# A change to a kernel

A Trainium2 kernel in Tile for eight cores. Each change is traced through the code before it is run; then its result is given, and at the end why.

## The inputs

From the reference program:

~~~python
D_MODEL = 1024
BATCH = 1
SEQ = 1024
DEPTH = 1
CTX_LEN = 256
GRID_W = 64
HEAD_DIM = 64
BRANCH_WIDTH = 512
N_BRANCH = 3
A_HEADS = 8
A_KV_HEADS = 2
WINDOW = 128
B_HEADS = 8
B_KV_HEADS = 2
C_HEADS = 4
C_DK = 128
C_DV = 128
CHUNK = 64
BLOCK = 128
D_FF = 2816
CONV_W = 3
ROPE_THETA = 10000.0
AXIS_ROPE_DIM = HEAD_DIM // 2
N_MOD = 6
EPS = 1e-6
NEG_BIG = -1e30
PROJ_SIZES = (A_HEADS * HEAD_DIM, A_KV_HEADS * HEAD_DIM, A_KV_HEADS * HEAD_DIM,
              B_HEADS * HEAD_DIM, B_KV_HEADS * HEAD_DIM, B_KV_HEADS * HEAD_DIM,
              C_HEADS * C_DK, C_HEADS * C_DK, C_HEADS * C_DK, C_HEADS * C_DV, C_HEADS * C_DV,
              N_BRANCH * D_MODEL)
PROJ_WIDTH = sum(PROJ_SIZES)
kernel_name = 'hybrid_gated_swa_axial_hgrn2_dit'
_drawn_inputs = setup_float32
def setup_float32(seed: int = 0) -> dict:
    key = jax.random.key(0)
    ks = jax.random.split(key, 22)
    nrm = lambda k, shape, s: jax.random.normal(k, shape, jnp.float32) * s
    L = DEPTH
    return {
        'x': nrm(ks[0], (BATCH, SEQ, D_MODEL), 1.0),
        'c': nrm(ks[1], (BATCH, D_MODEL), 1.0),
        'ctx': nrm(ks[2], (BATCH, CTX_LEN, D_MODEL), 1.0),
        'c_ctx': nrm(ks[3], (D_MODEL,), 1.0),
        'w_mod': nrm(ks[4], (L, D_MODEL, N_MOD * D_MODEL), 0.5 * D_MODEL ** -0.5),
        'b_mod': nrm(ks[5], (L, N_MOD * D_MODEL), 0.02),
        'norm_mix': 1.0 + nrm(ks[6], (L, D_MODEL), 0.05),
        'norm_ffn': 1.0 + nrm(ks[7], (L, D_MODEL), 0.05),
        'w_in': nrm(ks[8], (L, D_MODEL, PROJ_WIDTH), D_MODEL ** -0.5),
        'sink_a': nrm(ks[9], (L, A_HEADS), 0.5),
        'qn_b': 1.0 + nrm(ks[10], (L, HEAD_DIM), 0.05),
        'kn_b': 1.0 + nrm(ks[11], (L, HEAD_DIM), 0.05),
        'lb_fwd': nrm(ks[12], (L, C_HEADS * C_DK), 1.0),
        'lb_bwd': nrm(ks[13], (L, C_HEADS * C_DK), 1.0),
        'gn_c': 1.0 + nrm(ks[14], (L, C_DV), 0.05),
        'w_branch': nrm(ks[15], (L, N_BRANCH, BRANCH_WIDTH, D_MODEL), BRANCH_WIDTH ** -0.5),
        'w_out': nrm(ks[16], (L, D_MODEL, D_MODEL), D_MODEL ** -0.5),
        'w_up': nrm(ks[17], (L, D_MODEL, 2 * D_FF), D_MODEL ** -0.5),
        'w_dw': nrm(ks[18], (L, CONV_W, 2 * D_FF), CONV_W ** -0.5),
        'b_dw': nrm(ks[19], (L, 2 * D_FF), 0.02),
        'w_down': nrm(ks[20], (L, D_FF, D_MODEL), D_FF ** -0.5),
        'norm_final': 1.0 + nrm(ks[21], (D_MODEL,), 0.05),
    }
def setup_float32(seed=0):
    import zlib
    import numpy as np
    out = dict(_drawn_inputs(seed))
    spreads = {}
    factors = {'ctx': 4.834,
     'b_mod': 2.888,
     'norm_mix': 6.753,
     'norm_ffn': 3.6,
     'sink_a': 8.0,
     'qn_b': 8.0,
     'kn_b': 8.0,
     'gn_c': 8.0,
     'b_dw': 22.115}
    for name, (base, spread) in spreads.items():
        noise = np.random.default_rng([zlib.crc32(name.encode()), seed]).standard_normal(out[name].shape)
        drawn = base * np.exp(spread * noise) if base else spread * noise
        out[name] = jnp.asarray(drawn.astype(out[name].dtype))
    for name, factor in factors.items():
        out[name] = (out[name] * factor).astype(out[name].dtype)
    return out
def setup_inputs():
    return {k: jnp.asarray(v).astype(jnp.bfloat16) for k, v in setup_float32(0).items()}
~~~

## The kernel

This version passes the check below. Parts that the changes do not touch are left out, as marked.

~~~python
import numpy as np
import ml_dtypes
from concourse import mybir
import concourse.bass as bass
BF = mybir.dt.bfloat16
F32 = mybir.dt.float32
I32 = mybir.dt.int32
U8 = mybir.dt.uint8
AF = mybir.ActivationFunctionType
OP = mybir.AluOpType
AX = mybir.AxisListType
G8 = [list(range(8))]
EPS = 1e-6
def input_shard_spec():
    ax = ("core_a", "core_b", "hbm")
    return {"x": (None, ax, None), "ctx": (None, ax, None)}
def _tables():
    p = np.arange(128)
    ident = (p[:, None] == p[None, :]).astype(np.float32)
    anti = (p[:, None] + p[None, :] == 127).astype(np.float32)
    ones = np.ones((128, 128), np.float32)
    cbf = np.concatenate([ident, anti, ones], 1).astype(ml_dtypes.bfloat16)
    j, t = p[:, None] % 32, np.arange(32)[None, :]
    lv = [(j == t).astype(np.float32)]
    B = 1
# ... lines 26 to 45 left out
def kernel(tc, ins, outs):
    from contextlib import ExitStack
    with ExitStack() as es:
        _body(tc, ins, outs, es)
def _body(tc, ins, outs, es):
    nc = tc.nc
    V, A, T, P, SP = nc.vector, nc.scalar, nc.tensor, nc.gpsimd, nc.sync
    act, tt, ts, stt = A.activation, V.tensor_tensor, V.tensor_scalar, V.scalar_tensor_tensor
    strict = [True]
    def pin(i):
        return tc.keep_in_program_order(i) if strict[0] else i
    def ptt(*a):
        return tc.keep_in_program_order(P.tensor_tensor(*a))
    def mm(*a, **k):
        return pin(T.matmul(*a, **k))
    def tr(*a):
        return pin(T.transpose(*a))
    def run(g, n=None):
        while n is None or n > 0:
            if next(g, 0) == 0:
                return
            n = None if n is None else n - 1
    cbf_np, masks_np, rope_np, am_np, one_np = _tables()
# ... lines 69 to 72 left out
    d_am = nc.inline_tensor(am_np, name="d_am")
    cp = es.enter_context(tc.sbuf_pool(name="cp", bufs=1))
    wp = es.enter_context(tc.sbuf_pool(name="wp", bufs=8))
    tp = es.enter_context(tc.sbuf_pool(name="tp", bufs=2))
    ps = es.enter_context(tc.psum_pool(name="ps", bufs=4))
    pa = es.enter_context(tc.psum_pool(name="pa", bufs=2))
    def pst(shape, dt=F32):
        return ps.tile(shape, dt, name="mm")
    def psh(shape, dt=F32):
        return pa.tile(shape, dt, name="hg")
    slots = {"every": "s0", "KT": "s0", "Fl": "s18", "E": "s19", "mr": "s17", "Sall": "s3",
             "xm": "s18", "dSl": "s19", "tg": "s5", "Rm": "s17", "pay": "s5", "mgb": "s6", "qf": "s6", "mT": "s7", "kh2": "s7", "qhp": "s3", "mg": "s3",
             "h2": "s8", "kh0": "s8", "h2T": "s9", "sc": "s9", "kls": "s11", "xh": "s10", "ch": "s11", "kh1": "s11", "ob": "s11",
             "osend": "s12", "payc": "s12", "orecv": "s15", "Sb": "s14", "gc": "s13", "kl": "s15", "qT0": "s10", "cx": "s16", "qT1": "s16", "xo": "s3"}
    def sb(shape, dt, name):
        return cp.tile(shape, dt, name=name, tag="t" + slots.get(name, "_" + name))
# ... lines 89 to 91 left out
    cbf = sb([128, 384], BF, "cbf")
    ident, anti, ones = cbf[:, 0:128], cbf[:, 128:256], cbf[:, 256:384]
    def rowload(eng, i, nm, n):
        src = ins[nm][:] if nm == "c_ctx" else ins[nm][0]
        eng.dma_start(out=rows[i:i + n], in_=src.rearrange("(a b) -> a b", b=128))
    A.dma_start(out=xt[:], in_=ins["x"][0])
    rowload(A, 0, "c", 8)
# ... lines 99 to 108 left out
    def wload(parts, shape=(128, 8, 512)):
        w = wp.tile(list(shape), BF, name="w")
        for o, i in parts:
            dst = o(w)
            h = max(1, dst.shape[1] // 2)
            for lo, hi in ((0, h), (h, dst.shape[1])) if dst.shape[1] > 1 and len(parts) == 1 else ((0, dst.shape[1]),):
                ins_ = SP.dma_start(out=dst[:, lo:hi], in_=i[:, lo:hi])
                loads.append(ins_)
                if len(loads) > 3:
                    tc.add_manual_dep(ins_.ins, loads[-4].ins.name, mybir.DependencyInfo(mybir.DependencyClass.Sync, mybir.DependencyReason.DATA), reason="pace")
                if small and len(loads) > 3:
                    small.pop(0)()
        return w
    rope = sb([128, 128], F32, "rope")
    masks = sb([128, 112], U8, "masks")
# ... lines 124 to 129 left out
    KT = sb([128, 10, 4, 192], BF, "KT")
    kcl = sb([128, 4, 8, 32], BF, "kcl")
    KAl = sb([128, 2, 3, 128], BF, "KAl")
    def later(out, in_):
        small.append(lambda: SP.dma_start(out=out, in_=in_))
    later(rope[:], d_rope[bass.ds(pid_sp, 1)].rearrange("a p f -> (a p) f"))
    later(qkn[:, 0], ins["qn_b"][0:1].broadcast_to([128, 64]))
    later(qkn[:, 1], ins["kn_b"][0:1].broadcast_to([128, 64]))
    later(gnr[:], ins["gn_c"][0:1].broadcast_to([128, 128]))
    later(masks[:], d_masks[:, :])
    later(sink[:], ins["sink_a"][0:1].broadcast_to([128, 8]))
    later(am[:], d_am[bass.ds(pid_sp, 1)].rearrange("a p f -> (a p) f"))
    for g in (2, 3):
        later(KT[64:128, 1:9, g, 0:128], d_one[:, 0:1024].rearrange("p (r k) -> p r k", r=8))
    later(kcl[64:128].rearrange("p a r b -> p (a r b)"), d_one[:, 0:1024])
    later(KAl[64:128].rearrange("p a r b -> p (a r b)"), d_one[:, 0:768])
    for i in range(4):
        src = ins["w_dw"][0, i] if i < 3 else ins["b_dw"][0]
        later(dwr[i // 2][(i % 2) * 44:(i % 2) * 44 + 44], src.rearrange("(a b) -> a b", b=128))
    later(gfin[:], ins["norm_final"][:].unsqueeze(0).broadcast_to([128, 1024]))
    wmod = ins["w_mod"][0].rearrange("(k p) n -> p k n", p=128)
    w_in = ins["w_in"][0].rearrange("(k p) n -> p k n", p=128)
    def win(c0):
        return wload([(lambda w: w[:], w_in[:, :, c0:c0 + 512])])
    wm01 = wload([(lambda w: w[:, :, 0:256], wmod[:, :, bass.ds(pid_sp * 256, 256)])])
    wcf, wcb, wcq, wci = win(2048), win(2560), win(1536), win(3072)
    wkv = wload([(lambda w: w[:, :, 0:256], w_in[:, :, 512:768]), (lambda w: w[:, :, 256:512], w_in[:, :, 1280:1536])])
    waq, wbq = win(0), win(768)
    wcg = win(3584)
    wgt = [win(4096 + 512 * i) for i in range(6)]
    wm25 = wload([(lambda w: w[:], wmod[:, :, bass.ds(pid_sp * 512 + 2048, 512)])])
    while small:
        small.pop(0)()
    VV = sb([128, 10, 4, 65], BF, "VV")
    for s in (0, 9):
        P.memset(KT[0:64, s], 0.0)
        P.memset(VV[:, s], 0.0)
    Vp = sb([128, 4, 65], BF, "Vp")
    P.memset(Vp[:], 1.0)
    rp = pst([128, 80], BF)
    tr(rp[:], rows[0:80], ident[0:80, 0:80])
    vecT = sb([128, 80], F32, "vecT")
    V.tensor_copy(vecT[:], rp[:])
    th0 = sb([128, 16], F32, "th0")
    act(th0[:], vecT[:, 0:16], AF.Tanh, scale=0.5)
    scf = sb([128, 16], F32, "scf")
    stt(scf[:], th0[:], 1.0, vecT[:, 0:16], OP.add, OP.mult)
    scT = sb([128, 2, 8], BF, "scT")
    ts(scT[:].rearrange("p a b -> p (a b)"), scf[:], 0.5, None, OP.mult)
    def rstd_of(ss, n, name, np_=None, w=None):
        np_, w = np_ or ss.shape[0], w or ss.shape[1]
        def t_(sfx, dt=F32):
            return tp.tile([128, w], dt, name="r%d%s" % (w, sfx))[0:np_]
        ss = ss[0:np_, 0:w]
        v, sh, y = t_("v"), t_("s", I32), t_("y")
        ts(v, ss, 1.0 / n, EPS, OP.mult, OP.add)
        ts(sh, v.bitcast(I32), 1, None, OP.logical_shift_right)
        ts(y.bitcast(I32), sh, -1, 0x5F3759DF, OP.mult, OP.add)
        h = t_("h")
        ts(h, v, -0.5, None, OP.mult)
        for it in range(2):
            u, y2 = t_("u"), t_("y")
            if w == 1:
                stt(u, y, y, h, OP.mult, OP.mult)
# ... lines 194 to 197 left out
            y = y2
        return y
    mp = pst([128, 2, 2])
    for i in range(2):
# ... lines 202 to 205 left out
    mod_g = sb([128, 8, 4], F32, "mod_g")
    def gather(dst, src, pat, **kw):
        pairs = [(dst, src)] if not isinstance(dst, list) else list(zip(dst, src))
        with tc.collective(replica_groups=G8, shared_outs=[d for d, _ in pairs], sems=len(pairs)) as cc:
            ns = [cc.remote_dma_broadcast_einops(d, s, remote_sem=r, **{kw.get("kind", "repeat"): pat}) for (d, s), r in zip(pairs, cc.sems)]
            for (d, s), r, n in zip(pairs, cc.sems, ns):
                cc.wait_inc(r, n, acquire=[d])
# ... lines 213 to 225 left out
    for k in range(8):
        tr(xp[:, k], xh[:, k * 128:(k + 1) * 128], ident)
    cpp = pst([128, 8, 32], BF)
    for k in range(8):
        tr(cpp[:, k], ch[:, k * 128:(k + 1) * 128], ident[0:32, 0:32])
    mods = sb([128, 16, 2], F32, "mods")
    tt(mods[:], mod_g[:].rearrange("p r (i c) -> p (r i) c", c=2), vecT[:, 32:48].unsqueeze(2).broadcast_to([128, 16, 2]), OP.add)
    s1 = sb([128, 8, 2], F32, "s1")
    stt(s1[:], mods[:, 8:16], 1.0, vecT[:, 16:24].unsqueeze(2).broadcast_to([128, 8, 2]), OP.add, OP.mult)
    hT = sb([128, 8, 160], BF, "hT")
    for k in range(8):
        if k % 2:
            act(hT[:, k, 0:128], xp[:, k], AF.Identity, bias=mods[:, k, 0:1], scale=s1[:, k, 0:1])
            act(hT[:, k, 128:160], cpp[:, k], AF.Identity, bias=mods[:, k, 1:2], scale=s1[:, k, 1:2])
        else:
            ts(hT[:, k, 0:128], xp[:, k], s1[:, k, 0:1], mods[:, k, 0:1], OP.mult, OP.add)
            ts(hT[:, k, 128:160], cpp[:, k], s1[:, k, 1:2], mods[:, k, 1:2], OP.mult, OP.add)
    payt = sb([128, 8, 288], F32, "pay")
    pay = payt[:].bitcast(BF)
    payc = sb([32, 8, 128], BF, "payc")
    def fview(t, d):
        return payt[:, d, 64:224]
    for dr, w in ((0, wcf), (1, wcb)):
        for h in range(4):
            z = pst([128, 160])
            for k in range(8):
                mm(z[:], lhsT=w[:, k, h * 128:(h + 1) * 128], rhs=hT[:, k, :], start=k == 0, stop=k == 7)
            th = tp.tile([128, 160], F32, name="thf")
            act(th[:], z[:], AF.Tanh, scale=0.5)
            f = fview(pay, 2 * h + dr)
            if dr == 0:
                P.tensor_scalar(f, th[:], 0.5, 0.5, OP.mult, OP.add)
            else:
                P.tensor_scalar(f[:, 0:128], th[:, 0:128][:, ::-1], 0.5, 0.5, OP.mult, OP.add)
                P.tensor_scalar(f[:, 128:160], th[:, 128:160][:, ::-1], 0.5, 0.5, OP.mult, OP.add)
    for h in range(4):
# ... lines 262 to 264 left out
        th = tp.tile([128, 160], F32, name="thf")
# ... lines 266 to 276 left out
    act(pay2[:, :, 1, 448:576], z[:].rearrange("p (h e) -> p h e", h=4), AF.Copy)
    z = pst([128, 512])
    for k in range(8):
        mm(z[0:32], lhsT=hT[:, k, 128:160], rhs=wci[:, k, :], start=k == 0, stop=k == 7)
    act(payc2[:, :, 0], z[0:32].rearrange("p (h e) -> p h e", h=4), AF.Copy, scale=0.5)
    z = pst([128, 512])
    mm(z[0:32], lhsT=anti[0:32, 96:128], rhs=payc2[:, :, 0], start=True, stop=True)
    act(payc2[:, :, 1], z[0:32].rearrange("p (h e) -> p h e", h=4), AF.Copy)
    Rmt = sb([128, 8, 288], F32, "Rm")
    Rm = Rmt[:].bitcast(BF)
    Rc = sb([32, 8, 128], BF, "Rc")
    gather([Rmt[:], Rc[:]], [payt[:], payc[:]], "R p S f -> S p R f", kind="rearrange")
    qTs = [sb([128, 8, 128], BF, "qT%d" % br) for br in range(2)]
    for q_ in qTs:
        P.memset(q_[64:128], 0.0)
    zqs = []
    def qproj(w):
        z = pst([128, 512])
        for k in range(8):
            mm(z[:], lhsT=hT[:, k, 0:128], rhs=w[:, k, :], start=k == 0, stop=k == 7)
        zqs.append(z)
    def qfin(br):
        z = zqs[br]
        qn = tp.tile([128, 512], F32, name="qn", bufs=1)
        if br == 0:
            act(qn[:], z[:], AF.Copy)
        else:
            r = rms64(z[:], 8, 128, "q")
            tt(qn[:].rearrange("p (h d) -> p h d", h=8), z[:].rearrange("p (h d) -> p h d", h=8), r.unsqueeze(2).broadcast_to([128, 8, 64]), OP.mult)
        qb = tp.tile([128, 8, 64], BF, name="qb")
        do_rope(qb[:], qn[:].rearrange("p (h d) -> p h d", h=8), tq[:, br], 8, ptt)
        return qb
    def qtrans(br, qb):
        qp = pst([64, 8, 128], BF)
        for h in range(8):
            tr(qp[:, h], qb[:, h], ident)
        act(qTs[br][0:64], qp[:], AF.Copy)
    qproj(waq)
    kvp = pst([128, 512])
    for k in range(8):
        mm(kvp[:], lhsT=hT[:, k, 0:128], rhs=wkv[:, k, :], start=k == 0, stop=k == 7)
    kvc = pst([128, 512])
    for k in range(8):
        mm(kvc[0:32], lhsT=hT[:, k, 128:160], rhs=wkv[:, k, :], start=k == 0, stop=k == 7)
    kvv = kvp[:].rearrange("p (b s g d) -> p b s g d", b=2, s=2, g=2)
    cvv = kvc[0:32].rearrange("p (b s g d) -> p b s g d", b=2, s=2, g=2)
    Vpv = Vp[:].rearrange("p (b g) d -> p b g d", b=2)
    for b in range(2):
        act(Vpv[:, b, :, 0:64], kvv[:, b, 1], AF.Copy)
    cosd, sind = rope[:, 0:64], rope[:, 64:128]
    tq = sb([128, 2, 2, 64], F32, "tq")
    tk = sb([128, 2, 2, 64], F32, "tk")
    P.tensor_scalar(tq[:, 0].rearrange("p a b -> p (a b)"), rope[:], 0.125, None, OP.mult)
    P.tensor_copy(tk[:, 0].rearrange("p a b -> p (a b)"), rope[:])
    for t_, i in ((tq, 0), (tk, 1)):
        sw = qkn[:, i].rearrange("p (a b) -> p a b", b=2)[:, :, ::-1]
        P.tensor_tensor(t_[:, 1, 0], t_[:, 0, 0], qkn[:, i], OP.mult)
        P.tensor_tensor(t_[:, 1, 1].rearrange("p (a b) -> p a b", b=2), t_[:, 0, 1].rearrange("p (a b) -> p a b", b=2), sw, OP.mult)
    def rms64(src, n, np_, name):
        sq = tp.tile([128, 512], F32, name="sq", bufs=1)
        act(sq[0:np_, 0:n * 64], src, AF.Square)
        ss = tp.tile([128, 8], F32, name="ss8")
        V.reduce_sum(ss[0:np_, 0:n], sq[0:np_, 0:n * 64].rearrange("p (a b) -> p a b", b=64), axis=AX.X)
        return rstd_of(ss, 64, name, np_, n)
    def do_rope(out, src, tab, n, tt=tt):
        a = tp.tile([128, 512], F32, name="rpa", bufs=1)
        b = tp.tile([128, 512], F32, name="rpb", bufs=1)
        sw = src.rearrange("p h (a b) -> p h a b", b=2)[:, :, :, ::-1]
        a_ = a[:, 0:n * 64].rearrange("p (h d) -> p h d", h=n)
        b_ = b[:, 0:n * 64].rearrange("p (h d) -> p h d", h=n)
        tt(a_, src, tab[:, 0].unsqueeze(1).broadcast_to([128, n, 64]), OP.mult)
        for hh in range(0, n, 8):
            pass
        tt(b_.rearrange("p h (a b) -> p h a b", b=2), sw, tab[:, 1].rearrange("p (a b) -> p a b", b=2).unsqueeze(1).broadcast_to([128, n, 32, 2]), OP.mult)
        tt(out, a_, b_, OP.add)
    ssk = sb([128, 4], F32, "ssk")
    P.memset(ssk[:], 1.0)
    kk = sb([128, 4, 64], BF, "kk")
    kc = sb([32, 8, 64], BF, "kc")
    ka = tp.tile([128, 512], F32, name="qn", bufs=1)
    act(ka[:, 0:128], kvp[:, 0:128], AF.Copy)
    do_rope(kk[:, 0:2], ka[:, 0:128].rearrange("p (h d) -> p h d", h=2), tk[:, 0], 2)
    sq = tp.tile([128, 512], F32, name="sq", bufs=1)
    act(sq[:, 0:128], kvp[:, 256:384], AF.Square)
# ... lines 361 to 364 left out
    kn = tp.tile([128, 512], F32, name="qn", bufs=1)
    tt(kn[:, 0:128].rearrange("p (h d) -> p h d", h=2), kvv[:, 1, 0], r[:, 0:2].unsqueeze(2).broadcast_to([128, 2, 64]), OP.mult)
    do_rope(kk[:, 2:4], kn[:, 0:128].rearrange("p (h d) -> p h d", h=2), tk[:, 1], 2)
    act(kc[:, 0:2], cvv[:, 0, 0], AF.Copy)
    act(kc[:, 4:6], cvv[:, 0, 1], AF.Copy)
    act(kc[:, 6:8], cvv[:, 1, 1], AF.Copy)
    kcn = tp.tile([128, 512], F32, name="qn", bufs=1)
    kcn_ = kcn[0:32, 0:128].rearrange("p (h d) -> p h d", h=2)
    tt(kcn_, cvv[:, 1, 0], r[0:32, 2:4].unsqueeze(2).broadcast_to([32, 2, 64]), OP.mult)
    tt(kc[:, 2:4], kcn_, qkn[0:32, 1].unsqueeze(1).broadcast_to([32, 2, 64]), OP.mult)
    qproj(wbq)
    Kp = sb([64, 4, 192], BF, "Kp")
    kt = pst([64, 4, 128], BF)
    for i in range(4):
        tr(kt[:, i], kk[:, i], ident)
    act(Kp[:, :, 0:128], kt[:], AF.Copy)
    kt = pst([64, 8, 32], BF)
    for i in range(8):
        tr(kt[:, i], kc[:, i], ident[0:32, 0:32])
    act(Kp[:, :, 128:160], kt[:, 0:4], AF.Copy)
    act(Kp[:, :, 160:192], kt[:, 4:8], AF.Copy)
    gather([KT[0:64, 1:9].rearrange("p r a b -> p r (a b)"), VV[:, 1:9].rearrange("p r a b -> p r (a b)")],
           [Kp[:].rearrange("p a b -> p (a b)"), Vp[:].rearrange("p a b -> p (a b)")], "R p f -> S p R f")
    qa = qfin(0)
    qb_ = qfin(1)
    gc = sb([128, 512], F32, "gc")
    tg = sb([128, 6, 512], BF, "tg")
    gch = sb([128, 128], F32, "gch")
    P.tensor_scalar(gch[:], gnr[:], 0.5, None, OP.mult)
    def gate(i):
        w = wcg if i < 0 else wgt[i]
        z = pst([128, 512])
        for k in range(8):
            mm(z[:], lhsT=hT[:, k, 0:128], rhs=w[:, k, :], start=k == 0, stop=k == 7)
        if i >= 0:
            act(tg[:, i], z[:], AF.Tanh, scale=0.5)
            return
        th = tp.tile([128, 512], F32, name="sq", bufs=1)
        act(th[:], z[:], AF.Tanh, scale=0.5)
        stt(gc[:], th[:], 1.0, z[:], OP.add, OP.mult)
        gcv = gc[:].rearrange("p (h e) -> p h e", h=4)
        tt(gcv, gcv, gch[:].unsqueeze(1).broadcast_to([128, 4, 128]), OP.mult)
    Fl = sb([128, 8, 128], F32, "Fl")
    E = sb([128, 8, 128], F32, "E")
    P.memset(E[:], 1.0)
    ftc = sb([128, 8, 32], F32, "ftc")
    P.memset(ftc[:, :, 31], 0.0)
    one31 = sb([128, 8, 32], F32, "one31")
    P.memset(one31[:], 0.0)
    P.memset(one31[:, :, 31], 1.0)
    sct = sb([128, 8, 32], BF, "sct")
    P.memset(sct[:], 0.0)
    sc = sb([128, 8, 128], BF, "sc")
    P.memset(sc[:], 0.0)
    qhp = sb([128, 4, 8, 64], BF, "qhp")
    kh = [sb([128, 8, 128], BF, "kh%d" % i) for i in range(3)]
    for t_ in kh:
        P.memset(t_[:], 0.0)
    Rf = Rmt[:, :, 64:224]
    qv = Rm[:, :, 0:128]
    vv = Rm[:, :, 448:576]
    kl = sb([128, 8, 128], BF, "kl")
    kcx = sb([128, 8, 32], BF, "kcx")
    act(kl[:], Rf[:, :, 0:128], AF.Copy, scale=-1.0, bias=1.0)
    act(kcx[:], Rf[:, :, 128:160], AF.Copy, scale=-1.0, bias=1.0)
    dirv = V.snap(pid_v % 2)
    order = [V.snap(dirv * (7 - 2 * i) + i) for i in range(8)]
    def block_level(idx, kx, qx):
        n = 16 if idx else 32
        z = psh([128, 8, n])
        for s in range(8):
            for b in range(4):
                c = slice(32 * b, 32 * b + 32)
                mm(z[c, s], lhsT=kx[:, s, c], rhs=qx[:, s, n * b:n * b + n], start=True, stop=True, tile_position=(0, 32 * b))
        if idx == 0:
            V.copy_predicated(sct[:], masks[:, 0:32].unsqueeze(1).broadcast_to([128, 8, 32]), z[:])
        else:
            b_ = 16 // (1 << (idx - 1))
            r = "p s (b t) -> p s b t"
            mk = masks[:, 16 + 16 * idx:32 + 16 * idx].rearrange("p (b t) -> p b t", b=b_).unsqueeze(1).broadcast_to([128, 8, b_, 16 // b_])
            V.copy_predicated(sct[:].rearrange("p s (b h t) -> p s b h t", b=b_, h=2)[:, :, :, 1], mk, z[:].rearrange(r, b=b_))
    osend = sb([128, 8, 128], BF, "osend")
    def core_gen():
        block_level(0, kl[:], qv)
        B = 1
        li = 1
        while B < 128:
            nb = 128 // (2 * B)
            def v5(t_):
                return t_.rearrange("p s (b h t) -> p s b h t", b=nb, h=2)
            q_, k_ = qhp[:, li % 4], kh[li % 3][:]
            fsrc = Rf[:, :, 0:128] if B == 1 else Fl[:]
            tt(q_.rearrange("p s (b t) -> p s b t", b=nb), v5(qv)[:, :, :, 1], v5(fsrc)[:, :, :, 1], OP.mult)
            if B == 1:
                k_ = kl[:]
            else:
                ptt(v5(k_)[:, :, :, 0], v5(kl[:])[:, :, :, 0], v5(E[:])[:, :, :, 0], OP.mult)
            if B < 32:
                block_level(li, k_, q_)
            elif B == 32:
                z = psh([128, 8, 32])
                for s in range(8):
                    for b in (0, 64):
                        mm(z[b:b + 32, s], lhsT=k_[:, s, b:b + 32], rhs=q_[:, s, b // 2:b // 2 + 32], start=True, stop=True, tile_position=(0, b))
                for b in (0, 64):
                    act(sc[b:b + 32, :, b + 32:b + 64], z[b:b + 32], AF.Copy)
            else:
                z = psh([64, 8, 64])
                for s in range(8):
                    mm(z[:, s], lhsT=k_[:, s, 0:64], rhs=q_[:, s], start=True, stop=True)
                act(sc[0:64, :, 64:128], z[:], AF.Copy)
            f4 = Fl[:].rearrange("p s (b h t) -> p (s b) h t", b=nb, h=2)
            e4 = E[:].rearrange("p s (b h t) -> p (s b) h t", b=nb, h=2)
            m = 8 * nb
            if B == 1:
                act(v5(E[:])[:, :, :, 0], v5(fsrc)[:, :, :, 1], AF.Copy)
                act(v5(Fl[:])[:, :, :, 0], v5(fsrc)[:, :, :, 0], AF.Copy)
                tt(v5(Fl[:])[:, :, :, 1], v5(fsrc)[:, :, :, 0], v5(fsrc)[:, :, :, 1], OP.mult)
            else:
                tt(e4[:, :, 0], e4[:, :, 0], f4[:, :, 1, B - 1:B].broadcast_to([128, m, B]), OP.mult)
                tt(f4[:, :, 1], f4[:, :, 1], f4[:, :, 0, B - 1:B].broadcast_to([128, m, B]), OP.mult)
            if B == 1:
                act(ftc[:, :, 0:31], Rf[:, :, 129:160], AF.Copy)
                Ec = sb([128, 8, 32], F32, "Ec")
                V.tensor_tensor_scan(Ec[:].rearrange("p a b -> p (a b)")[:, ::-1], ftc[:].rearrange("p a b -> p (a b)")[:, ::-1],
                                     one31[:].rearrange("p a b -> p (a b)")[:, ::-1], 0.0, OP.mult, OP.add)
                Fc = sb([128, 8], F32, "Fc")
                tt(Fc[:], Ec[:, :, 0], Rf[:, :, 128], OP.mult)
                Gc = sb([128, 8], F32, "Gc")
                V.memset(Gc[:], 1.0)
                for i in range(6, -1, -1):
                    d, d1 = order[i], order[i + 1]
                    tt(Gc[:, bass.ds(d, 1)], Gc[:, bass.ds(d1, 1)], Fc[:, bass.ds(d1, 1)], OP.mult)
                tt(Ec[:], Ec[:], Gc[:].unsqueeze(2).broadcast_to([128, 8, 32]), OP.mult)
                ktc = sb([128, 8, 32], BF, "ktc")
                tt(ktc[:], kcx[:], Ec[:], OP.mult)
                kp_ = psh([32, 8, 128], BF)
                for s in range(8):
                    tr(kp_[:, s], ktc[:, s], ident)
                kcs = sb([32, 8, 128], BF, "kcs")
                act(kcs[:], kp_[:], AF.Copy)
                z = psh([128, 128])
                for s in range(8):
                    mm(z[:], lhsT=kcs[:, s], rhs=Rc[:, s], start=s == 0, stop=s == 7)
                S0 = sb([128, 128], F32, "S0")
                act(S0[:], z[:], AF.Copy)
            yield li
            B *= 2
            li += 1
        for b in range(4):
            c = slice(32 * b, 32 * b + 32)
            act(sc[c, :, c], sct[c], AF.Copy)
        q_, k_ = sb([128, 8, 128], BF, "qf"), kh[li % 3]
        tt(k_[:], kl[:], E[:], OP.mult)
        ptt(q_[:], qv, Fl[:], OP.mult)
        kp_ = psh([128, 8, 128], BF)
        for s in range(8):
            tr(kp_[:, s], k_[:, s], ident)
        yield 8
        kls = sb([128, 8, 128], BF, "kls")
        act(kls[:], kp_[:], AF.Copy)
        dSl = sb([128, 8, 128], F32, "dSl")
        for hf in range(2):
            z = psh([128, 4, 128])
            for s in range(4):
                mm(z[:, s], lhsT=kls[:, hf * 4 + s], rhs=vv[:, hf * 4 + s], start=True, stop=True)
            act(dSl[:, hf * 4:hf * 4 + 4], z[:], AF.Copy)
        yield 9
        Sall = sb([128, 8, 128], F32, "Sall")
        V.tensor_copy(Sall[:, bass.ds(order[0], 1)], S0[:].unsqueeze(1))
        for i in range(7):
            d, d1 = order[i], order[i + 1]
            stt(Sall[:, bass.ds(d1, 1)].rearrange("p a b -> p (a b)"), Sall[:, bass.ds(d, 1)].rearrange("p a b -> p (a b)"),
                Fl[:, bass.ds(d, 1), 127:128].rearrange("p a b -> p (a b)"), dSl[:, bass.ds(d, 1)].rearrange("p a b -> p (a b)"), OP.mult, OP.add)
        Sb = sb([128, 8, 128], BF, "Sb")
        act(Sb[:, 0:4], Sall[:, 0:4], AF.Copy)
        V.tensor_copy(Sb[:, 4:8], Sall[:, 4:8])
        for hf in range(2):
            z = psh([128, 4, 128])
            for s in range(4):
                sl = hf * 4 + s
                mm(z[:, s], lhsT=sc[:, sl], rhs=vv[:, sl], start=True, stop=False)
                mm(z[:, s], lhsT=q_[:, sl], rhs=Sb[:, sl], start=False, stop=True)
            act(osend[:, hf * 4:hf * 4 + 4], z[:], AF.Copy)
# ... lines 549 to 552 left out
    def attn_v():
        vps = pst([128, 2, 4, 64], BF)
        vct = sb([64, 4, 8, 32], BF, "vct")
        act(vct[:], KT[0:64, 1:9, :, 160:192].rearrange("p r a b -> p a r b"), AF.Copy)
        for j in range(2):
            for i in range(4):
                tr(vps[:, j, i], vct[:, i, 4 * j:4 * j + 4].rearrange("p a b -> p (a b)"), ident[0:64, 0:64])
        act(Vc[:, :, :, 0:64], vps[:], AF.Copy)
        act(kcl[0:64], KT[0:64, 1:9, :, 128:160].rearrange("p r a b -> p a r b"), AF.Copy)
    nms = {}
    def s_gen(br, g):
        qT = qTs[br]
        hs = range(4 * g, 4 * g + 4)
        mx = sb([128, 3, 4], F32, "mx%d%d" % (br, g))
        for i, h in enumerate(hs):
            if i % 2 == 0:
                zc = psh([128, 2, 256])
            mm(zc[:, i % 2], lhsT=qT[:, h], rhs=kcl[:, 2 * br + g].rearrange("p a b -> p (a b)"), start=True, stop=True)
            if i % 2:
                V.reduce_max(mx[:, 0, i - 1:i + 1], zc[:], axis=AX.X)
                yield 1
        for i, h in enumerate(hs):
            if br == 0:
                z = psh([128, 384])
                mm(z[:], lhsT=qT[:, h], rhs=KAl[:, g].rearrange("p a b -> p (a b)"), start=True, stop=False)
                mm(z[:, 0:128], lhsT=ident, rhs=am[:, 0:128], start=False, stop=False)
                mm(z[:, 256:384], lhsT=ident, rhs=am[:, 256:384], start=False, stop=True)
                V.reduce_max(mx[:, 1, i:i + 1], z[:], axis=AX.X)
                yield 1
            else:
                for j in range(2):
                    z = psh([128, 512])
                    mm(z[:].rearrange("p (a b) -> p a b", a=4), lhsT=qT[:, h], rhs=KT[:, 1 + 4 * j:5 + 4 * j, 2 + g, 0:128], start=True, stop=True)
                    V.reduce_max(mx[:, 1 + j, i:i + 1], z[:], axis=AX.X)
                    if j == 0 or i < 3:
                        yield 1
        m = sb([128, 4], F32, "m%d%d" % (br, g))
        tt(m[:], mx[:, 0], mx[:, 1], OP.max)
        if br == 0:
            tt(m[:], m[:], sink[:, 4 * g:4 * g + 4], OP.max)
        else:
            tt(m[:], m[:], mx[:, 2], OP.max)
        nm = sb([128, 4], BF, "nm%d%d" % (br, g))
        ts(nm[:], m[:], -1.0, None, OP.mult)
        nms[br, g] = nm
    def x_gen(br, g):
        qT, nm = qTs[br], nms[br, g]
        zr = pst([128, 4, 128])
        for i in range(4):
            mm(zr[:, i], lhsT=nm[:, i:i + 1].broadcast_to([128, 128]), rhs=ident, start=True, stop=True)
        act(qT[64:65, 4 * g:4 * g + 4], zr[64:65], AF.Copy)
        if br == 0:
            es0 = sb([128, 4], F32, "es%d" % g)
            tt(es0[:], nm[:], sink[:, 4 * g:4 * g + 4], OP.add)
            act(esk[:, 4 * g:4 * g + 4], es0[:], AF.Exp)
        y = pa.tile([128, 4, 65], F32, name="acc")
        chunks = [(kcl[:, 2 * br + g, 4 * j:4 * j + 4].rearrange("p a b -> p (a b)"), Vc[:, j, 2 * br + g], None) for j in range(2)]
        if br == 0:
            chunks += [(KAl[:, g, j], VAl[:, j, g], None if j == 1 else am[:, j * 128:(j + 1) * 128]) for j in range(3)]
        else:
            chunks += [(KT[:, 1 + j, 2 + g, 0:128], VV[:, 1 + j, 2 + g], None) for j in range(8)]
        n = len(chunks)
        yield 1
        zs = []
        def scores(c):
            kx, vx, mk = chunks[c]
            z = pst([128, 4, 128])
            mm(z[:], lhsT=kx, rhs=qT[:, 4 * g:4 * g + 4], start=True, stop=mk is None)
            if mk is not None:
                mm(z[:], lhsT=mk, rhs=ident.unsqueeze(1).broadcast_to([128, 4, 128]), start=False, stop=True)
            pt = tp.tile([128, 4, 128], BF, name="pt", bufs=3)
            act(pt[:], z[:], AF.Exp)
            zs.append(pt)
        scores(0)
        scores(1)
        for c in range(n):
            yield 1
            if c + 2 < n:
                scores(c + 2)
            for i in range(4):
                mm(y[:, i], lhsT=zs[c][:, i], rhs=chunks[c][1], start=(c == 0 and i == 0), stop=(c == n - 1 and i == 3), skip_group_check=True)
        den = tp.tile([128, 4], F32, name="den")
        if br == 0:
            tt(den[:], y[:, :, 64], esk[:, 4 * g:4 * g + 4], OP.add)
        else:
            V.tensor_copy(den[:], y[:, :, 64])
        rin = tp.tile([128, 4], F32, name="rin")
        V.reciprocal(rin[:], den[:])
        tt(yall[br][:, g * 256:(g + 1) * 256].rearrange("p (h d) -> p h d", h=4), y[:, :, 0:64], rin[:].unsqueeze(2).broadcast_to([128, 4, 64]), OP.mult)
    hc = core_gen()
    run(hc, 4)
    gate(-1)
    qtrans(0, qa)
    run(hc, 1)
    qtrans(1, qb_)
    run(hc, 1)
    gate(0)
    attn_v()
    run(hc, 1)
    gate(1)
    run(hc, 1)
    s0 = s_gen(1, 0)
    run(s0, 2)
    gate(2)
    run(hc, 1)
    run(s0, 2)
    gate(3)
    run(hc)
    orecv = sb([128, 8, 128], BF, "orecv")
    gather(orecv[:], osend[:], "R p S f -> S p R f", kind="rearrange")
    run(s0, 3)
    gate(4)
    run(s0)
    s1 = s_gen(1, 1)
    run(s1, 3)
    gate(5)
    x0 = x_gen(1, 0)
    for i in range(11):
        run(x0, 1)
        if i < 7:
            run(s1, 1)
    run(s1)
    run(x0)
    VAl = sb([128, 3, 2, 65], BF, "VAl")
    pv = V.snap(pid_v + 0)
    for g in range(2):
        V.tensor_copy(KAl[0:64, g], KT[0:64, bass.ds(pv, 3), g, 0:128])
    V.tensor_copy(VAl[:], VV[:, bass.ds(pv, 3), 0:2, :])
    mp = pst([128, 4])
    for i in range(4):
# ... lines 683 to 693 left out
    for i in range(2):
        z = pst([128, 88], BF)
        tr(z[:], dwr[i][:], ident[0:88, 0:88])
        V.tensor_copy(dwT[:, 2 * i:2 * i + 2].rearrange("p a b -> p (a b)"), z[:])
    P.tensor_scalar(dwT[:, :, 0:22], dwT[:, :, 0:22], 0.5, None, OP.mult)
    s2 = s_gen(0, 0)
    run(s2, 2)
    x1 = x_gen(1, 1)
    for i in range(11):
        run(x1, 1)
        if i % 2:
            run(s2, 1)
    run(s2)
    run(x1)
    s3 = s_gen(0, 1)
    run(s3, 3)
    wbr = [wload([(lambda w: w[:], ins["w_branch"][0, n].rearrange("(k p) d -> p k d", p=128))], (128, 4, 1024)) for n in (2, 1, 0)]
    wo = ins["w_out"][0].rearrange("(k p) d -> p k d", p=128)
    wout = [wload([(lambda w: w[:], wo[:, 4 * j:4 * j + 4, :])], (128, 4, 1024)) for j in range(2)]
    zo = pst([128, 512])
    ov = orecv[:].rearrange("p (h d) e -> p h d e", d=2)
    mm(zo[:].rearrange("p (h e) -> p h e", h=4), lhsT=ident, rhs=ov[:, :, 0], start=True, stop=False)
    mm(zo[:].rearrange("p (h e) -> p h e", h=4), lhsT=anti, rhs=ov[:, :, 1], start=False, stop=True)
    osq = tp.tile([128, 512], F32, name="sq", bufs=1)
# ... lines 718 to 721 left out
    yg = tp.tile([128, 512], F32, name="rpa", bufs=1)
    tt(yg[:], zo[:], gc[:], OP.mult)
    yc = sb([128, 512], BF, "yc")
    tt(yc[:].rearrange("p (h e) -> p h e", h=4), yg[:].rearrange("p (h e) -> p h e", h=4), ro.unsqueeze(2).broadcast_to([128, 4, 128]), OP.mult)
    mg = sb([128, 1024], F32, "mg")
    mgb = sb([128, 1024], BF, "mgb")
    def merge(i, n, y):
        yp = pst([128, 4, 128], BF)
        for k in range(4):
            tr(yp[:, k], y[:, k * 128:(k + 1) * 128], ident)
        yT = tp.tile([128, 4, 128], BF, name="yT")
        act(yT[:], yp[:], AF.Copy)
        for j in range(2):
# ... lines 735 to 740 left out
            else:
                tmp = tp.tile([128, 512], F32, name="rpb", bufs=1)
                stt(tmp[:], tg[:, 2 * n + j], 1.0, z[:], OP.add, OP.mult)
                if i == 1:
                    ptt(mg[:, sl], mg[:, sl], tmp[:], OP.add)
                else:
                    tt(mgb[:, sl], mg[:, sl], tmp[:], OP.add)
    x2 = x_gen(0, 0)
    run(x2, 1)
    merge(0, 2, yc)
    for i in range(6):
        run(x2, 1)
        run(s3, 1)
    run(s3)
    run(x2)
    x3 = x_gen(0, 1)
    run(x3, 2)
    merge(1, 1, yall[1])
    run(x3)
    strict[0] = False
    merge(2, 0, yall[0])
    def rowcast(col0, scale, name):
        dg = tp.tile([128, 8, 128], BF, name="dg", bufs=1)
        tt(dg[:], ident.unsqueeze(1).broadcast_to([128, 8, 128]), mod2[:, col0:col0 + 8].unsqueeze(2).broadcast_to([128, 8, 128]), OP.mult)
        o = mr[:, name]
        for j in range(2):
            z = pst([128, 512])
            mm(z[:], lhsT=ones, rhs=dg[:, 4 * j:4 * j + 4].rearrange("p a b -> p (a b)"), start=True, stop=True)
            act(o[:, j * 512:(j + 1) * 512], z[:], AF.Copy, scale=scale)
        return o
# ... lines 771 to 813 left out
    dn = [pa.tile([128, 512], F32, name="acc") for _ in range(2)]
    wu = wd = None
    for i in range(22):
# ... lines 817 to 826 left out
        cv = tp.tile([128, 2, 128], F32, name="cv", bufs=3)
        cv2 = tp.tile([128, 2, 128], F32, name="cv2", bufs=3)
# ... lines 829 to 833 left out
        tg_ = tp.tile([128, 128], F32, name="tgf", bufs=3)
        act(tg_[:], cv[:, 1], AF.Tanh, scale=0.5)
        sg = tp.tile([128, 128], F32, name="sgf", bufs=3)
        stt(sg[:], tg_[:], 1.0, cv[:, 1], OP.add, OP.mult)
        ab = tp.tile([128, 128], BF, name="ab", bufs=3)
# ... lines 839 to 857 left out
~~~

## The check

Each version is built for the chip and then run in the instruction-level simulator with its race detector on. The run must end, and the outputs must be finite and agree with the reference within bounds. A version can fail by a data race, a semaphore race, a deadlock, NaN or inf, wrong values, a read of memory that it has not written, or a refusal by the build. The simulator fills memory that was never written with NaN and refuses most reads of bytes that still belong to an earlier tile. Tile gives a tile its slot at its first write; tiles of one tag take their slots in the order in which the code first writes them, while other ready work may be reordered; a deadlock over slots is found when the kernel is built. The race detector takes semaphore waits and drains, with what follows from them, as order. Queue order serves between TensorE's matmuls and transposes, except in the row-tile case below; on another engine it does not order a compute instruction's write after an earlier compute instruction's read, whatever the distance. It also counts as data races, when nothing orders them, two engines on one PSUM bank and 32-partition quadrant, reads included; two matmuls from different row tiles of one tiling mode into one bank and quadrant; and two Pool instructions in which different Q7 cores both read or both write the same 16 partitions, the cores being counted from each operand's start partition. A wait on an engine's compute instruction covers its earlier compute instructions. Most reads of SBUF or PSUM bytes last written under another tensor's name are refused, padding included.

## Change 1, to the kernel above

~~~diff
--- before.py
+++ after.py
@@ -240,6 +240,22 @@
         else:
             ts(hT[:, k, 0:128], xp[:, k], s1[:, k, 0:1], mods[:, k, 0:1], OP.mult, OP.add)
             ts(hT[:, k, 128:160], cpp[:, k], s1[:, k, 1:2], mods[:, k, 1:2], OP.mult, OP.add)
+    Fl = sb([128, 8, 128], F32, "Fl")
+    E = sb([128, 8, 128], F32, "E")
+    P.memset(E[:], 1.0)
+    ftc = sb([128, 8, 32], F32, "ftc")
+    P.memset(ftc[:, :, 31], 0.0)
+    one31 = sb([128, 8, 32], F32, "one31")
+    P.memset(one31[:], 0.0)
+    P.memset(one31[:, :, 31], 1.0)
+    sct = sb([128, 8, 32], BF, "sct")
+    P.memset(sct[:], 0.0)
+    sc = sb([128, 8, 128], BF, "sc")
+    P.memset(sc[:], 0.0)
+    qhp = sb([128, 4, 8, 64], BF, "qhp")
+    kh = [sb([128, 8, 128], BF, "kh%d" % i) for i in range(3)]
+    for t_ in kh:
+        P.memset(t_[:], 0.0)
     payt = sb([128, 8, 288], F32, "pay")
     pay = payt[:].bitcast(BF)
     payc = sb([32, 8, 128], BF, "payc")
@@ -289,7 +305,7 @@
     qTs = [sb([128, 8, 128], BF, "qT%d" % br) for br in range(2)]
     for q_ in qTs:
         P.memset(q_[64:128], 0.0)
-    zqs = []
+    zqs, qbs = [], []
     def qproj(w):
         z = pst([128, 512])
         for k in range(8):
@@ -304,8 +320,18 @@
             r = rms64(z[:], 8, 128, "q")
             tt(qn[:].rearrange("p (h d) -> p h d", h=8), z[:].rearrange("p (h d) -> p h d", h=8), r.unsqueeze(2).broadcast_to([128, 8, 64]), OP.mult)
         qb = tp.tile([128, 8, 64], BF, name="qb")
-        do_rope(qb[:], qn[:].rearrange("p (h d) -> p h d", h=8), tq[:, br], 8, ptt)
-        return qb
+        qbs.append(qb)
+        yield 1
+        src, tab = qn[:].rearrange("p (h d) -> p h d", h=8), tq[:, br]
+        a_ = tp.tile([128, 8, 64], F32, name="dg", bufs=1)
+        b_ = tp.tile([128, 8, 64], F32, name="rpa", bufs=1)
+        sw = src.rearrange("p h (a b) -> p h a b", b=2)[:, :, :, ::-1]
+        ptt(a_[:], src, tab[:, 0].unsqueeze(1).broadcast_to([128, 8, 64]), OP.mult)
+        yield 1
+        ptt(b_[:].rearrange("p h (a b) -> p h a b", b=2), sw, tab[:, 1].rearrange("p (a b) -> p a b", b=2).unsqueeze(1).broadcast_to([128, 8, 32, 2]), OP.mult)
+        yield 1
+        ptt(qb[:], a_[:], b_[:], OP.add)
+        yield 1
     def qtrans(br, qb):
         qp = pst([64, 8, 128], BF)
         for h in range(8):
@@ -385,8 +411,8 @@
     act(Kp[:, :, 160:192], kt[:, 4:8], AF.Copy)
     gather([KT[0:64, 1:9].rearrange("p r a b -> p r (a b)"), VV[:, 1:9].rearrange("p r a b -> p r (a b)")],
            [Kp[:].rearrange("p a b -> p (a b)"), Vp[:].rearrange("p a b -> p (a b)")], "R p f -> S p R f")
-    qa = qfin(0)
-    qb_ = qfin(1)
+    qa, qb_ = qfin(0), qfin(1)
+    run(qa, 1)
     gc = sb([128, 512], F32, "gc")
     tg = sb([128, 6, 512], BF, "tg")
     gch = sb([128, 128], F32, "gch")
@@ -404,22 +430,6 @@
         stt(gc[:], th[:], 1.0, z[:], OP.add, OP.mult)
         gcv = gc[:].rearrange("p (h e) -> p h e", h=4)
         tt(gcv, gcv, gch[:].unsqueeze(1).broadcast_to([128, 4, 128]), OP.mult)
-    Fl = sb([128, 8, 128], F32, "Fl")
-    E = sb([128, 8, 128], F32, "E")
-    P.memset(E[:], 1.0)
-    ftc = sb([128, 8, 32], F32, "ftc")
-    P.memset(ftc[:, :, 31], 0.0)
-    one31 = sb([128, 8, 32], F32, "one31")
-    P.memset(one31[:], 0.0)
-    P.memset(one31[:, :, 31], 1.0)
-    sct = sb([128, 8, 32], BF, "sct")
-    P.memset(sct[:], 0.0)
-    sc = sb([128, 8, 128], BF, "sc")
-    P.memset(sc[:], 0.0)
-    qhp = sb([128, 4, 8, 64], BF, "qhp")
-    kh = [sb([128, 8, 128], BF, "kh%d" % i) for i in range(3)]
-    for t_ in kh:
-        P.memset(t_[:], 0.0)
     Rf = Rmt[:, :, 64:224]
     qv = Rm[:, :, 0:128]
     vv = Rm[:, :, 448:576]
@@ -483,31 +493,6 @@
             else:
                 tt(e4[:, :, 0], e4[:, :, 0], f4[:, :, 1, B - 1:B].broadcast_to([128, m, B]), OP.mult)
                 tt(f4[:, :, 1], f4[:, :, 1], f4[:, :, 0, B - 1:B].broadcast_to([128, m, B]), OP.mult)
-            if B == 1:
-                act(ftc[:, :, 0:31], Rf[:, :, 129:160], AF.Copy)
-                Ec = sb([128, 8, 32], F32, "Ec")
-                V.tensor_tensor_scan(Ec[:].rearrange("p a b -> p (a b)")[:, ::-1], ftc[:].rearrange("p a b -> p (a b)")[:, ::-1],
-                                     one31[:].rearrange("p a b -> p (a b)")[:, ::-1], 0.0, OP.mult, OP.add)
-                Fc = sb([128, 8], F32, "Fc")
-                tt(Fc[:], Ec[:, :, 0], Rf[:, :, 128], OP.mult)
-                Gc = sb([128, 8], F32, "Gc")
-                V.memset(Gc[:], 1.0)
-                for i in range(6, -1, -1):
-                    d, d1 = order[i], order[i + 1]
-                    tt(Gc[:, bass.ds(d, 1)], Gc[:, bass.ds(d1, 1)], Fc[:, bass.ds(d1, 1)], OP.mult)
-                tt(Ec[:], Ec[:], Gc[:].unsqueeze(2).broadcast_to([128, 8, 32]), OP.mult)
-                ktc = sb([128, 8, 32], BF, "ktc")
-                tt(ktc[:], kcx[:], Ec[:], OP.mult)
-                kp_ = psh([32, 8, 128], BF)
-                for s in range(8):
-                    tr(kp_[:, s], ktc[:, s], ident)
-                kcs = sb([32, 8, 128], BF, "kcs")
-                act(kcs[:], kp_[:], AF.Copy)
-                z = psh([128, 128])
-                for s in range(8):
-                    mm(z[:], lhsT=kcs[:, s], rhs=Rc[:, s], start=s == 0, stop=s == 7)
-                S0 = sb([128, 128], F32, "S0")
-                act(S0[:], z[:], AF.Copy)
             yield li
             B *= 2
             li += 1
@@ -520,7 +505,6 @@
         kp_ = psh([128, 8, 128], BF)
         for s in range(8):
             tr(kp_[:, s], k_[:, s], ident)
-        yield 8
         kls = sb([128, 8, 128], BF, "kls")
         act(kls[:], kp_[:], AF.Copy)
         dSl = sb([128, 8, 128], F32, "dSl")
@@ -529,6 +513,31 @@
             for s in range(4):
                 mm(z[:, s], lhsT=kls[:, hf * 4 + s], rhs=vv[:, hf * 4 + s], start=True, stop=True)
             act(dSl[:, hf * 4:hf * 4 + 4], z[:], AF.Copy)
+        yield 8
+        act(ftc[:, :, 0:31], Rf[:, :, 129:160], AF.Copy)
+        Ec = sb([128, 8, 32], F32, "Ec")
+        V.tensor_tensor_scan(Ec[:].rearrange("p a b -> p (a b)")[:, ::-1], ftc[:].rearrange("p a b -> p (a b)")[:, ::-1],
+                             one31[:].rearrange("p a b -> p (a b)")[:, ::-1], 0.0, OP.mult, OP.add)
+        Fc = sb([128, 8], F32, "Fc")
+        tt(Fc[:], Ec[:, :, 0], Rf[:, :, 128], OP.mult)
+        Gc = sb([128, 8], F32, "Gc")
+        V.memset(Gc[:], 1.0)
+        for i in range(6, -1, -1):
+            d, d1 = order[i], order[i + 1]
+            tt(Gc[:, bass.ds(d, 1)], Gc[:, bass.ds(d1, 1)], Fc[:, bass.ds(d1, 1)], OP.mult)
+        tt(Ec[:], Ec[:], Gc[:].unsqueeze(2).broadcast_to([128, 8, 32]), OP.mult)
+        ktc = sb([128, 8, 32], BF, "ktc")
+        tt(ktc[:], kcx[:], Ec[:], OP.mult)
+        kp_ = psh([32, 8, 128], BF)
+        for s in range(8):
+            tr(kp_[:, s], ktc[:, s], ident)
+        kcs = sb([32, 8, 128], BF, "kcs")
+        act(kcs[:], kp_[:], AF.Copy)
+        z = psh([128, 128])
+        for s in range(8):
+            mm(z[:], lhsT=kcs[:, s], rhs=Rc[:, s], start=s == 0, stop=s == 7)
+        S0 = sb([128, 128], F32, "S0")
+        act(S0[:], z[:], AF.Copy)
         yield 9
         Sall = sb([128, 8, 128], F32, "Sall")
         V.tensor_copy(Sall[:, bass.ds(order[0], 1)], S0[:].unsqueeze(1))
@@ -640,29 +649,36 @@
         V.reciprocal(rin[:], den[:])
         tt(yall[br][:, g * 256:(g + 1) * 256].rearrange("p (h d) -> p h d", h=4), y[:, :, 0:64], rin[:].unsqueeze(2).broadcast_to([128, 4, 64]), OP.mult)
     hc = core_gen()
-    run(hc, 4)
+    run(hc, 2)
+    run(qa, 1)
+    run(hc, 1)
+    run(qa, 1)
+    run(hc, 1)
+    run(qa)
+    run(qb_, 2)
     gate(-1)
-    qtrans(0, qa)
     run(hc, 1)
-    qtrans(1, qb_)
+    run(qb_, 1)
+    qtrans(0, qbs[0])
     run(hc, 1)
+    run(qb_)
     gate(0)
+    run(hc, 2)
+    qtrans(1, qbs[1])
+    gate(1)
     attn_v()
-    run(hc, 1)
-    gate(1)
-    run(hc, 1)
     s0 = s_gen(1, 0)
     run(s0, 2)
+    run(hc, 1)
     gate(2)
-    run(hc, 1)
     run(s0, 2)
-    gate(3)
     run(hc)
     orecv = sb([128, 8, 128], BF, "orecv")
     gather(orecv[:], osend[:], "R p S f -> S p R f", kind="rearrange")
     run(s0, 3)
+    gate(3)
+    run(s0)
     gate(4)
-    run(s0)
     s1 = s_gen(1, 1)
     run(s1, 3)
     gate(5)
~~~

### Trace

1. Hunks, in order.
 - Hunk 1: after `hT`, adds the tiles `Fl`, `E`, `ftc`, `one31`, `sct`, `sc`, `qhp`, `kh[0..2]` and their Pool memsets. Tags: ts18, ts19, ts9, ts3, ts8, ts11, ts7 and own-name tags.
 - Hunk 2: `zqs, qbs = [], []`.
 - Hunk 3: `qfin` becomes a generator. Its rope is written inline on Pool, with `a_` under `tp` name "dg" and `b_` under "rpa"; `do_rope` used "rpa" and "rpb".
 - Hunk 4: `qa, qb_` become generators, and `run(qa, 1)` follows the K/V gather.
 - Hunk 5: removes the tile block of hunk 1 from its old place.
 - Hunks 6 to 8: the block that makes `Ec`, `Fc`, `Gc`, `ktc`, `kcs`, `S0` moves from the `B == 1` trip to after `dSl`; `yield 8` moves from before `kls` to after `dSl`. PSUM tag "hg".
 - Hunk 9: reorders the driver: `hc`, `qa`, `qb_`, gates, `qtrans`, `attn_v`, `s0`.

2. Hunk 1, slots. Does the early memset of `kh1` (ts11) hit `ch`? The printed reads of `ch` are `tr(cpp[:, k], ch[:, k * 128:(k + 1) * 128], ...)`, above the new place. The release therefore precedes the memset, and Tile emits the wait on TensorE. `kls` and `ob`, also in ts11, come later. TensorE's transposes of `ch` do not depend on any later Pool work, so Pool cannot block itself there.

3. The other moved slots. `E` shares ts19 only with `dSl`, first written in `core_gen`. `sc` shares ts9 with `h2T`, `kh0` shares ts8 with `h2`, and `kh2` shares ts7 with `mT`; by their names these belong to the later merge and feed-forward part, whose lines are partly left out. `Fl` and `qhp` have no memset, so their first writes stay inside `core_gen`: the copy at `B == 1` and `tt(q_...)`. The slot order for ts18 and ts3 is unchanged. No new byte is claimed.

4. Could a name be rebound between the new and the old place? The printed lines between assign `payt`, `pay`, `z`, `th`, `f`, `Rmt`, `Rm`, `kk`, `kc`, `ka`, `kn`, `kt`, `Kp` and others, but none of `Fl`, `E`, `sc`, `sct`, `kh`, `qhp`. Lines 262 to 276 are partly left out and are not guessed at. `core_gen` closes over these names and runs much later.

5. Hunk 3, tile sizes. "dg" in `rowcast` is `[128, 8, 128]` BF = 8*128*2 = 2048 bytes; the new `a_` is `[128, 8, 64]` F32 = 8*64*4 = 2048. "rpa" is 512*4 = 2048, and `b_` is 2048. No growth. The operands are SBUF tiles: `qn`, `tq`, `a_`, `b_`, `qb`. The PSUM reads of `z` stay on ScalarE and VectorE, which matters because the Trainium skill (PSUM page) says GpSimd cannot touch PSUM. The multiply and add views have the same shapes as `do_rope` built with n = 8.

6. Generator trips. `run` stops only when `next(g, 0) == 0`, and `qfin` yields 1. Stages: (1) `qn` filled, `qbs.append(qb)`; (2) `a_`; (3) `b_`; (4) the add; then the end. The driver gives qa: 1 after the gather, then 1 (`a_`), 1 (`b_`), `run(qa)` (add, yield, end). Then qb_: 2 (`qn` and `a_`), 1 (`b_`), `run(qb_)` (add). `qbs[0]` is from qa because its stage 1 runs long before qb_ starts; `qbs[1]` is from qb_.

7. Is a single-buffer `tp` tile taken over too early? "qn" of qa is last read at stage 3, before `run(qb_, 2)` writes the next "qn". "dg" and "rpa" of qa are last read in the add, also before. qb_ holds "qn", "dg" and later "rpa" across `gate(-1)`, two runs of `hc` and `qtrans(0, ...)`. `gate(-1)` takes "sq", whose rms64 use in qb_ ended at stage 1; `core_gen` takes nothing from `tp`. "qb" has two buffers for two tiles. Tile order is feasible.

8. Pool neighbours: the new `ptt` calls fall between the `ptt` of `core_gen` for li = 2, 3, 4 and so on, all pinned in code order. The Trainium skill (GPSIMD page) warns that consecutive Pool instructions are no barrier between Q7 cores. All these operands start at partition 0 and span 128, so core k touches the same 16 partitions in each. The reuse of "dg" by qb_ is a write after qa's Pool read; it is a new tile on a released slot, so Tile's release wait orders it rather than the queue.

9. PSUM "mm", four slots. `zqs[1]` is now held until `run(qb_, 2)`. Is a fifth `pst` first written while slots are stuck? After `kt`, `run(qa, 1)` reads and releases `zqs[0]`. Until `run(qb_, 2)` the driver runs only `hc`, which uses `psh`. `gate(-1)` comes after `rms64` and the `tt` that end `zqs[1]`. No shortage.

10. Hunks 6 to 8. Yields of `hc`: li runs 1 to 7 for B = 1, 2, 4, 8, 16, 32, 64, then 8, then 9. The driver takes 2, 1, 1, 1, 1, 2, 1 = 9, and `run(hc)` ends it, so `osend` is complete before its gather. Only `psh` tiles are taken: first `kp_` is consumed by `act(kls[:], kp_[:])` before the name is rebound; the two `z` of `dSl` are copied out before `yield 8`; the second `kp_` is consumed by `kcs`, and `z` by `S0`. No "hg" tile is held across a yield, so `s_gen` in between finds both slots usable.

11. Does the moved block read changed data? It reads `ftc`, `one31`, `Rf[:, :, 128:160]`, `kcx`, `Rc` and `order`. The loop writes `Fl`, `E`, `sct`, `sc`, `qhp`, `kh`, none of these. `mr`, which shares ts17 with `Rm`, comes after. It rebinds `kp_`, `z`, `d`, `d1` and `i` only; `q_` still names "qf" for the final matmuls. `S0` is written before `yield 9` and read by `Sall` after it. `dSl` takes ts19 after `tt(k_[:], kl[:], E[:])`; `Ec` has its own tag, and nothing reads `E` later.

12. `kls` takes ts11 from `kh1`. `kh1` is last used at li = 7 (7 % 3 = 1) by the `B == 64` matmuls; the final `k_` is `kh[8 % 3]` = `kh2`. The matmuls come earlier, so the order holds.

13. Driver order. `qtrans(0, qbs[0])` follows `run(qa)`; `qtrans(1, qbs[1])` follows `run(qb_)`. `s0 = s_gen(1, 0)` needs `qTs[1]`, `kcl` and `KT`: `qtrans(1)` and `attn_v()` both precede `run(s0, 2)`. `s0` has 2 + 7 = 9 yields; 2 + 2 + 3 = 7 are taken, and `run(s0)` finishes it, setting `nms[1, 0]` before `x_gen(1, 0)`. All of `gate(-1)` to `gate(5)` are still called once, each before `tg` or `gc` is read. `tg` takes ts5 after `payt`'s gather.

14. Collectives: the order of those up to `orecv` (mod, Rm, K/V, orecv) and the count of all are unchanged, so no semaphore wait changes meaning. `orecv` takes ts15 from `kl`, last read by the `k_` multiply earlier in `hc`; `shared_outs` names it in the gather as before.

15. Weighing. Nothing found fails. The riskiest new access is the Pool memset of `kh1` into the slot of `ch`, closed by the `tr(cpp[:, k], ch[...])` reads above it in code order; second is qb_'s long hold of "qn" and "dg", closed by `run(qa)` before `run(qb_, 2)`. The forecast is a pass.

Verdict before the run: it passes the check (chance of passing: 88 in 100).

### Result

The version passed the check.

## Why change 1 passed

A near version deadlocked:

~~~text
concourse.bass_interp.DeadlockException: Deadlock detected!
Tile qT1_531 (needed by I-533, InstMemset from kernel.py::307) is waiting for a slot of tag 'ts16' of pool 'cp' (bufs=1); all of that tag's slots are held by cx_110.
Tile ch_301 (needed by I-302, InstTensorScalarPtr from kernel.py::240) is waiting for a slot of tag 'ts11' of pool 'cp' (bufs=1); all of that tag's slots are held by kh1_222.
Tile w_179 (needed by I-180, InstDMACopy from kernel.py::115) is waiting for a slot of tag 'w' (without tag= or offset=, a tile's tag is its name) of pool 'wp' (bufs=8); all of that tag's slots are held by w_140, w_144, w_149, w_154, w_159, w_164, w_169, w_174.
[cut]
~~~

From that version to this one:

~~~diff
--- before.py
+++ after.py
@@ -167,20 +167,4 @@
     Vp = sb([128, 4, 65], BF, "Vp")
     P.memset(Vp[:], 1.0)
-    Fl = sb([128, 8, 128], F32, "Fl")
-    E = sb([128, 8, 128], F32, "E")
-    P.memset(E[:], 1.0)
-    ftc = sb([128, 8, 32], F32, "ftc")
-    P.memset(ftc[:, :, 31], 0.0)
-    one31 = sb([128, 8, 32], F32, "one31")
-    P.memset(one31[:], 0.0)
-    P.memset(one31[:, :, 31], 1.0)
-    sct = sb([128, 8, 32], BF, "sct")
-    P.memset(sct[:], 0.0)
-    sc = sb([128, 8, 128], BF, "sc")
-    P.memset(sc[:], 0.0)
-    qhp = sb([128, 4, 8, 64], BF, "qhp")
-    kh = [sb([128, 8, 128], BF, "kh%d" % i) for i in range(3)]
-    for t_ in kh:
-        P.memset(t_[:], 0.0)
     rp = pst([128, 80], BF)
     tr(rp[:], rows[0:80], ident[0:80, 0:80])
@@ -257,4 +241,20 @@
             ts(hT[:, k, 0:128], xp[:, k], s1[:, k, 0:1], mods[:, k, 0:1], OP.mult, OP.add)
             ts(hT[:, k, 128:160], cpp[:, k], s1[:, k, 1:2], mods[:, k, 1:2], OP.mult, OP.add)
+    Fl = sb([128, 8, 128], F32, "Fl")
+    E = sb([128, 8, 128], F32, "E")
+    P.memset(E[:], 1.0)
+    ftc = sb([128, 8, 32], F32, "ftc")
+    P.memset(ftc[:, :, 31], 0.0)
+    one31 = sb([128, 8, 32], F32, "one31")
+    P.memset(one31[:], 0.0)
+    P.memset(one31[:, :, 31], 1.0)
+    sct = sb([128, 8, 32], BF, "sct")
+    P.memset(sct[:], 0.0)
+    sc = sb([128, 8, 128], BF, "sc")
+    P.memset(sc[:], 0.0)
+    qhp = sb([128, 4, 8, 64], BF, "qhp")
+    kh = [sb([128, 8, 128], BF, "kh%d" % i) for i in range(3)]
+    for t_ in kh:
+        P.memset(t_[:], 0.0)
     payt = sb([128, 8, 288], F32, "pay")
     pay = payt[:].bitcast(BF)
~~~

The place that could most easily have broken is the moved block of `Fl`, `E`, `sc` and `kh` with its Pool memsets, because `kh1` shares tag "ts11" with `ch`, and `cp` has `bufs=1`. The deciding rule comes from the message and the check's text: a tile takes its slot at its first write, tiles of one tag in code order, and the slot is free only after the earlier tile's last access.

In the passing version `for t_ in kh: P.memset(t_[:], 0.0)` stands after `tr(cpp[:, k], ch[:, k * 128:(k + 1) * 128], ...)`, so `ch` is written, read and released first.

In the near version the same lines stood right after `P.memset(Vp[:], 1.0)`, before `ch` is written. The message ties to that: "Tile ch_301 ... waiting for a slot of tag 'ts11' ... held by kh1_222". After its memset `kh1` is used only in `core_gen`, whose operands need `hT`, made from `cpp`, which needs `ch`: a cycle. The lines on `qT1` behind `cx` and `w` behind eight weight tiles are likely consequences: the printed matmuls on `wcf`, `wcb`, `wci`, `wkv`, `waq` and `wbq` read `hT`, and no use of `cx` is printed. The build found the cycle, so nothing reaches a chip.

The trace in hindsight. Step 2 decided it: it asked whether the `kh1` memset meets `ch` in ts11 and closed it with the `tr(cpp...)` reads; the near version's message names this pair.

Step 3, "`E` shares ts19 only with `dSl`", holds; it does not name the other tiles of ts18 and ts3 (`xm`, `Sall`, `mg`, `xo`), but nothing it says of those slots is wrong. Step 13, "`s0` has 2 + 7 = 9 yields", recounts right: 2, then 8 trips less one. Step 10's 9 also holds.

These sentences are false as worded, without effect on the verdict. Step 6 says that `run` stops only when `next(g, 0) == 0`; it also stops when its count `n` is used up. Step 7 has qb_ hold "qn" across `qtrans(0, ...)` and two runs of `hc`; its last read is the `b_` multiply in `run(qb_, 1)`, after one run of `hc` and before `qtrans(0, qbs[0])`. Step 9 says that until `run(qb_, 2)` the driver runs only `hc`; it also advances `qa`, which takes no PSUM tile there. Step 11 lists `kp_`, `z`, `d`, `d1` and `i` as the only names rebound; the moved block's loops rebind `s` too.

Steps 3 and 4 rested partly on left-out lines (the uses of `h2`, `h2T`, `mT`, lines 262 to 276 and 361 to 364); the pass settles those.

To carry over. When first writes of tiles in a one-buffer pool move earlier, list every tile of each shared tag and check that the new place still follows the last read of the one before it.
